# A change to a kernel

A Trainium2 kernel in Tile. Each change is traced through the code before it is run; then its result is given, and at the end why.

## The inputs

From the reference program:

~~~python
D_MODEL = 1024
BATCH = 1
SEQ = 1024
DEPTH = 1
CHUNK = 64
Q_BLOCK = 128
MEM_LEN = 256
EPS = 1e-6
MLA_HEADS = 4
MLA_Q_RANK = 256
MLA_KV_RANK = 128
MLA_NOPE = 64
MLA_ROPE = 32
MLA_V = 128
ROPE_THETA = 10000.0
FOX_HEADS = 4
FOX_DIM = 64
CHK_HEADS = 4
CHK_DIM = 64
CHK_LEFT = 8
BAND = (CHK_LEFT + 1) * CHUNK
REL_MAX = 128
REL_SIZE = (CHUNK - 1) + REL_MAX + 1
A_WIDTH = MLA_HEADS * MLA_V
B_WIDTH = FOX_HEADS * FOX_DIM
C_WIDTH = CHK_HEADS * CHK_DIM
MIX_WIDTH = A_WIDTH + B_WIDTH + C_WIDTH
IN_SIZES = (MLA_Q_RANK, MLA_KV_RANK, MLA_ROPE,
            B_WIDTH, B_WIDTH, B_WIDTH, FOX_HEADS,
            C_WIDTH, C_WIDTH, C_WIDTH)
IN_WIDTH = sum(IN_SIZES)
IN_SPLIT_POINTS = tuple(int(v) for v in np.cumsum(IN_SIZES)[:-1])
CROSS_HEADS = 4
CROSS_DIM = 128
CROSS_WIDTH = CROSS_HEADS * CROSS_DIM
FFN_HIDDEN = ((-(-(8 * D_MODEL) // 3) + 255) // 256) * 256
DEPTH_2 = 2
N_A = DEPTH_2 // 2
N_B = DEPTH_2 - N_A
EXPAND = 2
A_WIDTH_2 = EXPAND * D_MODEL
def setup_inputs(seed=0):
    out = dict(first_inputs(seed))
    for name, value in second_inputs(seed + 1).items():
        if name != "x":
            out[name + "_2"] = value
    return out
def setup_inputs(seed=0):
    import zlib
    import numpy as np
    out = dict(_drawn_inputs(seed))
    spreads = {}
    factors = {'norm_cross': 8.0,
     'norm_mem': 8.0,
     'norm_g_2': 4.283,
     'ada_b_2': 3.867,
     'a_scale_2': 3.146,
     'kv_norm_g_2': 8.0,
     'kv_ada_b_2': 8.0,
     'b_sinks_2': 50.548,
     'rel_bias_2': 3.385}
    for name, (base, spread) in spreads.items():
        noise = np.random.default_rng([zlib.crc32(name.encode()), seed]).standard_normal(out[name].shape)
        drawn = base * np.exp(spread * noise) if base else spread * noise
        out[name] = jnp.asarray(drawn.astype(out[name].dtype))
    for name, factor in factors.items():
        out[name] = (out[name] * factor).astype(out[name].dtype)
    return out
~~~

## The kernel

This version passes the check below. Parts that the changes do not touch are left out, as marked.

~~~python
from contextlib import ExitStack, contextmanager, nullcontext
import concourse.bass as bass
import concourse.tile as tile
from concourse import mybir
from concourse._compat import with_exitstack
F32 = mybir.dt.float32
F32R = mybir.dt.float32r
BF16 = mybir.dt.bfloat16
AF = mybir.ActivationFunctionType
ALU = mybir.AluOpType
AX = mybir.AxisListType
PSUM = bass.MemoryType.PSUM
DRAM = bass.MemoryType.DRAM
S = 1024
HW = 512
# ... lines 16 to 29 left out
def run(*gens):
    for g in gens:
        for _ in g:
            pass
def chain(*gens):
    for g in gens:
        yield from g
def weave(main, fill=None, rate=0.0, bg=(), every=1, lower=nullcontext):
    credit, n = 0.0, 0
    bg = list(bg)
# ... lines 40 to 61 left out
def take(g, n):
    for _ in range(n):
        t = next(g, DONE)
        if t is DONE:
            return
        yield t
def mix(main, bg, every=1):
    for n, t in enumerate(main, 1):
# ... lines 70 to 75 stand in the diff
    V, A, G, T = nc.vector, nc.scalar, nc.gpsimd, nc.tensor
    cst = ctx.enter_context(tc.tile_pool(name="cst", bufs=1))
    tmpp = ctx.enter_context(tc.tile_pool(name="tmpp", bufs=3))
    smp = ctx.enter_context(tc.tile_pool(name="smp", bufs=23))
    wp = ctx.enter_context(tc.tile_pool(name="wp", bufs=3))
    dr = ctx.enter_context(tc.tile_pool(name="dr", bufs=1, space=DRAM))
# ... lines 82 to 87 left out
    def on(name, priority=0):
# ... lines 89 to 92 left out
    def tmp(name="tmp"):
        tmps[0] += 1
        second = tmps[0] % 5 in (1, 3) if lane[0] is None else lane[0] == "fill"
        return tmpp.tile([128, 528], F32, tag="tmp2" if second else "tmp", name=name, bufs=2 if second else 3)
    def mmtile(name="mm"):
        return ps_mm.tile([128, HW], F32, tag="mm", name=name)
    turn = [0]
    def wide(name="wd"):
        turn[0] += 1
        return sctile(name) if turn[0] % 5 else mmtile(name)
    def optile(name="op"):
        return ps_op.tile([128, HW], F32, tag="op", name=name)
    def sctile(name="sc"):
        return ps_sc.tile([128, HW], F32, tag="sc", name=name)
    def tptile(name="tp"):
        return ps_tp.tile([128, HW], F32, tag="tp", name=name)
    def small(w=8, name="sm"):
        if lane[0] == "fill":
            return smp.tile([128, 8], F32, tag="sm2", name=name, bufs=8)[:, :w]
# ... lines 112 to 144 stand in the diff
                (G if pool_split[0] else V).tensor_tensor(out=wl[:, sl], in0=raw[:, sl], in1=wh[:, sl].bitcast(F32),
                                                          op=ALU.subtract)
            wtile[key] = (wh, wl)
            wpos[1] += 1
            load_w(wpos[1] + 2)
    def getw(key):
# ... lines 151 to 157 stand in the diff
        for c in range(2):
            plan(("in_v", b, c), I["w_in_v"][b, c])
    plan("ukv", I["w_ukv"], 768)
    plan("uq", I["w_uq"])
# ... lines 162 to 167 left out
    for f in range(2):
        plan(("o_c", f), I["w_o_c"][f])
    for f in range(4):
        plan(("cq", f), I["w_cq"][f])
# ... lines 172 to 192 stand in the diff
        for s in range(2):
            for e in range(2 if (g, s) == (3, 1) else 1):
                plan(("z", g * 4 + s * 2, e), I["a_w_in"][16 + g * 4 + s * 2])
                plan(("z", g * 4 + s * 2 + 1, e), I["a_w_in"][16 + g * 4 + s * 2 + 1])
# ... lines 197 to 212 left out
    def split(h, l, src):
        A.activation(out=h, in_=src, func=AF.Copy)
        V.tensor_tensor(out=l, in0=src, in1=h.bitcast(F32), op=ALU.subtract)
    def gcopy(out, src):
        G.tensor_scalar(out=out, in0=src.bitcast(F32), scalar1=1.0, scalar2=1.0, op0=ALU.mult, op1=ALU.mult)
# ... lines 218 to 227 left out
    def mm3(ps, wh, wl, xh, xl, start, stop):
        ins = T.matmul(ps, lhsT=wh, rhs=xh, start=start, stop=False)
        for p in list(pins):
            p[0] -= 1
            if p[0] < 0:
                pins.remove(p)
                tc.add_manual_dep(ins.ins, p[1].name, mybir.DependencyInfo(
                    mybir.DependencyClass.NoSync, mybir.DependencyReason.DATA), reason="pin")
        T.matmul(ps, lhsT=wl, rhs=xh, start=False, stop=False)
        T.matmul(ps, lhsT=wh, rhs=xl, start=False, stop=stop)
# ... lines 238 to 240 left out
    ident = cst.tile([128, 128], F32, name="ident")
# ... lines 242 to 246 left out
    ada = cst.tile([128, 64], F32, name="ada")
# ... lines 248 to 251 left out
        def __init__(self, n, width=HW, eng=None, scale=None):
            self.n, self.width, self.eng, self.acc = n, width, eng or V, None
            self.scale = scale
        def add(self, a, i=0):
            kw = {} if self.scale is None else {"scale": self.scale(i)}
            if self.acc is None:
                self.acc = tmpp.tile([128, HW], F32, tag="acc", name="acc", bufs=3)[:, :self.width]
# ... lines 259 to 280 left out
        V.tensor_scalar(out=v, in0=ss, scalar1=1.0 / n, scalar2=eps, op0=ALU.mult, op1=ALU.add)
# ... lines 282 to 284 left out
        G.tensor_tensor(out=r, in0=v, in1=half[:, :v.shape[-1]], op=ALU.pow)
# ... lines 286 to 288 left out
        ps = (mmtile if lane[0] == "fill" else tptile)("spr")[:, :w]
# ... lines 290 to 295 left out
        A.activation(out=o, in_=ps, func=AF.Copy)
# ... lines 297 to 299 left out
        (eng or V).tensor_tensor(out=xn, in0=a, in1=r, op=ALU.mult)
# ... lines 301 to 306 left out
    def g_apply(aps, r, gains, X, shifts=None, k0=0):
        for i, a in enumerate(aps):
            apply_norm(a, r, gains(i), X[0][:, k0 + i, :], X[1][:, k0 + i, :], None if shifts is None else shifts(i))
            yield 0.0
    def order(nf, tail=2):
# ... lines 312 to 316 left out
    def g_dense(wsel, seq, kt, X, evac, ps_of=None, k0=0, first=None):
        first = first or (lambda f: wsel(f)[0])
        for f, hf in seq:
            key, off = wsel(f)
            wh, wl = getw(key)
            ps = (ps_of or wide)()
            Xh, Xl = X[hf]
            for k in range(kt):
                sl = slice(off + k * 128, off + (k + 1) * 128)
                mm3(ps, wh[:, sl], wl[:, sl], Xh[:, k0 + k, :], Xl[:, k0 + k, :], k == 0, k == kt - 1)
                if k == kt - 1:
                    evac(f, hf, ps)
                if k == min(1, kt - 1):
                    ahead(first(f))
                yield 0.65
# ... lines 332 to 334 left out
    d_v = dr.tile([8, 128, 512], F32, name="d_v")
    d_bc = dr.tile([4, 128, 384], F32, name="d_bc")
    d_bs = dr.tile([16, 128, 384], F32, name="d_bs")
# ... lines 338 to 343 stand in the diff
    maskb = afix.tile([128, 3, 128], BF16, name="maskb")
    chunkm = afix.tile([128, 128], F32, name="chunkm")
    yap = yast.enter_context(tc.tile_pool(name="yap", bufs=1, side="right"))
    ya = yap.tile([128, 4, S], F32, name="ya")
    keep = keepst.enter_context(tc.tile_pool(name="keep", bufs=1))
    def keep4(name, dt, rows=128):
# ... lines 350 to 360 left out
    X = [(xp.tile([128, 8, HW], F32R, name=f"xih{hf}"), xp.tile([128, 8, HW], F32R, name=f"xil{hf}"))
# ... lines 362 to 383 left out
        V.tensor_tensor(out=rope[0:64, hs(hf)], in0=rope[0:64, hs(hf)], in1=rx[0:64, hs(hf)], op=ALU.mult)
# ... lines 385 to 401 left out
        for hf in range(2):
# ... lines 403 to 419 left out
        mk = pool.tile([128, 3, 128], F32, name="mk")
        nc.sync.dma_start(out=mk, in_=I["k_masks"])
        oh = pool.tile([96, 2, 384], F32, name="oh")
# ... lines 423 to 428 left out
        A.activation(out=ta[0:4], in_=lf, func=AF.Abs)
        yield 0.0
        V.tensor_copy(out=maskb, in_=mk)
        V.tensor_copy(out=chunkm, in_=mk[:, 1, :])
        A.activation(out=ta[0:4], in_=ta[0:4], func=AF.Exp, scale=-1.0)
# ... lines 434 to 437 left out
        A.activation(out=ta[0:4], in_=ta[0:4], func=AF.Ln, bias=one4)
        bv = pool.tile([4, 384], F32, name="bv")
        V.tensor_copy(out=bv, in_=psb[:4, :384])
        V.tensor_scalar(out=bv, in0=bv, scalar1=psb[:4, 0:1], scalar2=None, op0=ALU.subtract)
        nc.sync.dma_start(out=d_bc, in_=bv.rearrange("h (o t) -> h o t", o=1).to_broadcast([4, 128, 384]))
        yield 0.0
        V.scalar_tensor_tensor(out=ta[0:4], in0=lf, scalar=0.0, in1=ta[0:4], op0=ALU.min, op1=ALU.subtract)
        V.tensor_scalar(out=ta[0:4], in0=ta[0:4], scalar1=-1.0, scalar2=None, op0=ALU.mult)
        V.tensor_tensor_scan(out=lf, data0=one4.to_broadcast([4, S]), data1=ta[0:4], initial=0.0, op0=ALU.mult, op1=ALU.add)
# ... lines 447 to 469 left out
    with tc.tile_pool(name="ring", bufs=1) as ring:
# ... lines 471 to 489 left out
        run(weave(g_dense(inw, [(3, 0), (3, 1)], 8, X, evac_in), bg=[gm], every=2))
    seq = [(f, hf) for f in range(4, 12) for hf in range(2)]
    with tc.tile_pool(name="aset", bufs=1) as aset:
# ... lines 493 to 500 left out
        for i, (ps, o, bias) in enumerate(segs):
# ... lines 502 to 515 left out
        for i, (ps, o, _) in enumerate(segs):
# ... lines 517 to 522 left out
        V.reciprocal(out=sm[:, 0:1], in_=sm[:, 0:1])
        G.tensor_scalar(out=p[:, :K], in0=p[:, :K], scalar1=sm[:, 0:1], scalar2=1.0, op0=ALU.mult, op1=ALU.mult)
    def g_attend(pool, rows, scores, maxes, exps, norm, items_after, live_max, head=None, ptb=2):
        groups, tpend, ppend, pmax, pexp = [], None, None, None, None
        r, u, live = 0, 0, 0
# ... lines 528 to 597 left out
        tiles, bg = {}, [None, None]
# ... lines 599 to 636 left out
        A.activation(out=t[a, :w], in_=ps[b, :w], func=AF.Copy)
        V.tensor_tensor(out=dst, in0=ps[a, :w], in1=t[a, :w], op=ALU.add)
    yb, yc = ya[:, 0:2, :], ya[:, 2:4, :]
    with tc.tile_pool(name="at", bufs=1, side="right") as at:
# ... lines 641 to 766 left out
                    t[seq[i]] = tmpp.tile([128, HW], F32, tag="acc", name="xt", bufs=3)
                    nc.sync.dma_start(out=t[seq[i]], in_=src[:, f, hs(hf)])
            load(0)
            def evac(f, hf, ps):
                load(seq.index((f, hf)) + 1)
                x_ = t.pop((f, hf))
                V.tensor_tensor(out=x_, in0=x_, in1=ps, op=ALU.add)
                nc.sync.dma_start(out=dst[:, f, hs(hf)], in_=x_)
# ... lines 775 to 815 left out
        def scores64(ps, h, qs, ks, more=()):
# ... lines 817 to 888 left out
        def g_fill():
# ... lines 890 to 894 left out
            Y = ysplit()
# ... lines 896 to 901 left out
            Y = ysplit()
# ... lines 903 to 913 left out
        Y = ysplit()
        gy = g_ynorm(yc, 2, 6, Y)
        run(weave(fill, bg=[gy], every=2))
# ... lines 917 to 936 stand in the diff
            self.gate, self.raw = gate, raw
        def __call__(self, f, hf, ps):
            if self.gate is None:
# ... lines 940 to 948 left out
        A.activation(out=X[hf][0][:, f, :], in_=xt(f, hf), func=AF.Copy, scale=gains(f))
        V.scalar_tensor_tensor(out=X[hf][1][:, f, :], in0=xt(f, hf), scalar=gains(f),
                               in1=X[hf][0][:, f, :].bitcast(F32), op0=ALU.mult, op1=ALU.subtract)
    def g_raw_split(hf, gains, X):
        for f in range(8):
            raw_split(f, hf, gains, X)
            yield 0.0
    def g_norm(nm, hf, gains, X, shifts=None):
        r = nm.rstd()
        yield 0.0
        yield from g_apply([xt(k, hf) for k in range(8)], r, gains, X, shifts)
    seqA, seqB = [(f, 0) for f in range(8)], [(f, 1) for f in range(8)]
    owc = lambda f: (("o_c", f // 4), (f % 4) * 256)
    X = [Xtile(), Xtile()]
    gn = lambda i: vc("norm_cross", i)
    res, rq = Residual(eng=G, raw=lambda f, hf: raw_split(f, hf, gn, X)), []
    oc0 = lambda f: ("o_c", 0)
    run(g_dense(owc, seqA, 2, Y, res, wide, first=oc0))
    slack[:] = P_QA
    rq.append(res.nm[0].rstd())
    run(g_dense(owc, seqB, 2, Y, res, wide, first=oc0))
# ... lines 970 to 972 left out
    with tc.tile_pool(name="cr", bufs=1) as cr:
# ... lines 974 to 1024 left out
            def norm(row, st):
                pt, sm = st
                V.reciprocal(out=sm, in_=sm)
                for e in range(2):
                    G.tensor_scalar(out=pt[:, e, :], in0=pt[:, e, :], scalar1=sm[:, e:e + 1], scalar2=1.0,
                                    op0=ALU.mult, op1=ALU.mult)
# ... lines 1031 to 1054 left out
        run(g_dense(cqw, [(0, 0), (1, 0), (0, 1), (1, 1)], 8, X, evac_q, first=lambda f: ("cq", 0)))
# ... lines 1056 to 1064 left out
        res = Residual()
        coA = g_dense(cow[0], seqA, 4, Xo, res, mmtile)
        run(weave(g_cross_half(1, Xo[1]), coA, 0.75))
        run(coA)
# ... lines 1069 to 1084 stand in the diff
            yield 0.0
            yield 0.0
            psb = tptile("psb")
            T.matmul(psb[:16, :384], lhsT=oh[0:32, 384:400], rhs=oh[0:32, 0:384], start=True, stop=True)
            yield 1.0
            bv = mk[0:16, 0:384]
# ... lines 1091 to 1103 stand in the diff
            for k in range(8):
                raw = raws.pop(k)
                if k == 0:
                    tc.keep_in_program_order(
                        V.tensor_scalar(out=acc, in0=raw, scalar1=cact[:, 0:1], scalar2=None, op0=ALU.mult))
                else:
                    V.scalar_tensor_tensor(out=acc, in0=raw, scalar=cact[:, k:k + 1], in1=acc,
# ... lines 1111 to 1175 stand in the diff
            V.scalar_tensor_tensor(out=ada[:, so:so + 8], in0=ada[:, so:so + 8], scalar=1.0, in1=vc(gname, gi, 8),
                                   op0=ALU.add, op1=ALU.mult)
        sums = [(Norm(1024), Norm(1024, eng=G, scale=lambda i: vc("final_norm", i))) for _ in range(2)]
        gg = smp.tile([128, 8], F32, tag="gg", name="gg", bufs=1)
        V.tensor_tensor(out=gg, in0=vc("final_norm", 0, 8), in1=ada[:, 8:16], op=ALU.mult)
        def add_sums(f, hf, ps):
# ... lines 1182 to 1184 left out
        def g_two_norms(hf, Xo, x5):
            slack[:] = P_TB if hf else P_TA
            v = [mean(nm.total(), 1024, e) for nm, e in zip(sums[hf], (EPS, 0.0))]
            V.scalar_tensor_tensor(out=v[1], in0=v[0], scalar=EPS, in1=v[1], op0=ALU.mult, op1=ALU.add)
            r2 = spread(power(v[1]))
            x5.append(power(v[0]))
            yield 0.0
            yield from g_apply([xt(k, hf) for k in range(8)], r2, lambda i: gg[:, i:i + 1], Xo,
                               lambda i: ada[:, i:i + 1])
        def g_x5(hf, x5):
            r1 = spread(x5[hf])
            yield 0.0
            for k in range(8):
# ... lines 1198 to 1207 stand in the diff
        Ph = pl.tile([128, 4, S], F32R, name="Ph")
        Pl = pl.tile([128, 4, S], F32R, name="Pl")
        carry = pl.tile([128, 4, 16], F32, name="carry")
        def evac_u(win, f, hf, ps):
            u = tmp("u")
            if hf == 0:
                V.memset(u[:, 0:16], 0.0)
            else:
                V.tensor_copy(out=u[:, 0:16], in_=carry[:, f, :])
            A.activation(out=u[:, 16:528], in_=ps, func=AF.Copy)
            if hf == 0:
                V.tensor_copy(out=carry[:, f, :], in_=u[:, 512:528])
            src, step, lo = u, 1, 17 - win
            while step < win:
                d = tmp("pd")
                lo += step
                V.tensor_tensor(out=d[:, lo - 1:528], in0=src[:, lo - 1:528], in1=src[:, lo - 1 - step:528 - step],
                                op=ALU.add)
                src = d
                step *= 2
            if hf == 0:
                V.tensor_tensor(out=src[:, 16:16 + win], in0=src[:, 16:16 + win], in1=cnt[:, 0:win], op=ALU.mult)
                V.tensor_scalar(out=src[:, 16:16 + win], in0=src[:, 16:16 + win], scalar1=float(win), scalar2=None,
                                op0=ALU.mult)
            V.scalar_tensor_tensor(out=u[:, 16:528], in0=src[:, 16:528], scalar=1.0 / win, in1=u[:, 16:528],
                                   op0=ALU.mult, op1=ALU.subtract)
            split(Ph[:, f, hs(hf)], Pl[:, f, hs(hf)], u[:, 16:528])
# ... lines 1235 to 1262 left out
        gate = Residual(norm=False, gate=lambda f: ada[:, 16 + f:17 + f])
# ... lines 1264 to 1273 left out
        for g in range(4):
# ... lines 1275 to 1278 left out
            gu = g_dense(lambda f: (("u", g * 4 + f), 0), useq, 8, X, lambda f, hf, ps: evac_u(win, f, hf, ps), wide,
                         first=(lambda f: ("u", 0 if f < 2 else f)) if g == 0 else None)
# ... lines 1281 to 1284 left out
            for s in range(2):
                last = (g, s) == (3, 1)
                Y = [pl.tile([128, 2, 2, HW], F32R, tag=f"Y{e}", name="Y") for e in "hl"]
                for e, halves in enumerate(((0,), (1,)) if last else ((0, 1),)):
# ... lines 1289 to 1291 left out
                    gz = g_dense(lambda f: (("z", g * 4 + s * 2 + f, e), 0), zseq, 8, X, evac_z, wide)
                    gy = chain(g_group(g, s, e, halves, Y),
                               g_aout(g, s, e, [(f, hf) for hf in halves for f in range(8)], Y, rg if last else gate))
# ... lines 1295 to 1301 stand in the diff
    pool_split[0] = True
    kv = ctx.enter_context(tc.tile_pool(name="kv", bufs=1))
    k1 = [kv.tile([128, S], F32R, name=f"k1{i}") for i in range(2)]
# ... lines 1305 to 1311 left out
        A.activation(out=k1[0][0:64, hs(hf)], in_=ps[0:64], func=AF.Copy)
        A.activation(out=k1[1][64:128, hs(hf)], in_=ps[64:128], func=AF.Copy)
        V.tensor_tensor(out=k2[0][0:64, hs(hf)], in0=ps[0:64], in1=k1[0][0:64, hs(hf)].bitcast(F32), op=ALU.subtract)
        V.tensor_tensor(out=k2[1][64:128, hs(hf)], in0=ps[64:128], in1=k1[1][64:128, hs(hf)].bitcast(F32), op=ALU.subtract)
# ... lines 1316 to 1320 left out
        A.activation(out=vt[hf], in_=ps, func=AF.Copy)
    def v_tokens(hf):
        tp = tptile("vtp")
# ... lines 1324 to 1326 left out
        t4 = slice(4 * hf, 4 * hf + 4)
        src = tp.rearrange("p (t h d) -> p t h d", t=4, h=2)
        A.activation(out=vv[:, t4, :, 0:64], in_=src, func=AF.Copy)
        V.tensor_tensor(out=vv[:, t4, :, 64:128], in0=src, in1=vv[:, t4, :, 0:64].bitcast(F32), op=ALU.subtract)
    r[1] = rg.nm[1].rstd()
    kw = lambda f: ("kv_k", 0)
    vw = lambda f: ("kv_v", 0)
# ... lines 1334 to 1340 stand in the diff
        hl = lambda t: (slice(64, 128), slice(0, 64)) if t >= 4 else (slice(0, 64), slice(64, 128))
        def evac_sq(t, hf, ps):
            hi, lo = hl(t)
# ... lines 1344 to 1351 left out
            zs_[t, hf] = tmpp.tile([128, HW], F32, tag="acc", name="zs", bufs=3)
# ... lines 1353 to 1357 left out
        def g_q(t, hf, first=None):
# ... lines 1359 to 1426 left out
            def get():
                if b % 2 == 0:
                    opt["o"] = optile("ops")
                return opt["o"]
# ... lines 1431 to 1452 left out
        gate = Residual(norm=False, gate=lambda f: ada[:, 40 + f:41 + f])
# ... lines 1454 to 1486 left out
                    next(stream)
                bst_load(t + 1)
        stream = g_stream()
# ... lines 1490 to 1496 stand in the diff
        run(g_q(0, 1), g_z(0, 1))
        run(weave(g_attend(sw, [(t, b) for t in range(8) for b in range(8)], s_scores, s_max, s_exp, s_norm, s_items, 4,
                           s_head),
                  stream, 2.0))
        run(stream)
        gate = Residual(gate=lambda f: ada[:, 40 + f:41 + f])
# ... lines 1503 to 1505 left out
        def g_fin(hf):
# ... lines 1507 to 1509 left out
            for k in range(8):
                t = tmp("fo")[:, :HW]
                V.scalar_tensor_tensor(out=t, in0=xt(k, hf), scalar=vc("final_g_2", k), in1=r, op0=ALU.mult, op1=ALU.mult)
                nc.sync.dma_start(out=out[:, k, hs(hf)], in_=t)
                yield 0.0
# ... lines 1515 to 1522 stand in the diff
    f32 = np.float32
    r = {}
    def ft(w, kt=None):
        K, F = w.shape
        return w.reshape(K // 128, 128, F // 128, 128).transpose(2, 1, 0, 3).reshape(F // 128, 128, K)
    def rows(w):
        return w.reshape(-1, 128, w.shape[1])
# ... lines 1530 to 1549 left out
    def several(w, n):
        return w.reshape(-1, n, 128, w.shape[2]).transpose(0, 2, 1, 3).reshape(-1, 128, n * w.shape[2])
    r["w_o_a"] = several(wo[:, :, 0:512], 2)
    r["w_o_b"] = several(wo[:, :, 512:768], 4)
    r["w_o_c"] = several(wo[:, :, 768:1024], 4)
    r["w_cq"] = ft(a["w_cq"][0])
# ... lines 1556 to 1562 stand in the diff
    gw = a["a_w_group_2"][0].reshape(4, 4, 128, 2, 2, 128)
    r["a_w_group"] = gw.transpose(0, 3, 2, 4, 1, 5).reshape(8, 128, 1024)
    r["a_w_out"] = rows(a["a_w_out_2"][0])
    r["w_kv_k"] = ft(a["w_kv_2"][:, :128])[0]
# ... lines 1567 to 1572 left out
    for n, (o, wd) in VCOLS.items():
# ... lines 1574 to 1592 left out
    oh = (np.arange(192)[:, None] == idx[None, :])
# ... lines 1594 to 1604 left out
def kernel(**inputs):
# ... lines 1606 to 1610 left out
    for name, a in _layout(inputs).items():
        arrays[f"in_{name}"] = a
        aps[name] = nc.dram_tensor(f"in_{name}", a.shape, F32, kind="ExternalInput").ap()
# ... lines 1614 to 1616 left out
    res = _run(nc, [arrays], core_ids=[0]).results[0]["out_0"]
    return _np.ascontiguousarray(res.transpose(2, 1, 0).reshape(1, S, 1024))
~~~

## The check

Each version is built for the chip and then run in the instruction-level simulator with its race detector on. The run must end, and the outputs must be finite and agree with the reference within bounds. A version can fail by a data race, a semaphore race, a deadlock, NaN or inf, wrong values, a read of memory that it has not written, or a refusal by the build. The simulator fills memory that was never written with NaN and refuses most reads of bytes that still belong to an earlier tile. Tile gives a tile its slot at its first write; tiles of one tag take their slots in the order in which the code first writes them, while other ready work may be reordered; a deadlock over slots is found when the kernel is built. The race detector takes semaphore waits and drains, with what follows from them, as order. Queue order serves between TensorE's matmuls and transposes, except in the row-tile case below; on another engine it does not order a compute instruction's write after an earlier compute instruction's read, whatever the distance. It also counts as data races, when nothing orders them, two engines on one PSUM bank and 32-partition quadrant, reads included; two matmuls from different row tiles of one tiling mode into one bank and quadrant; and two Pool instructions in which different Q7 cores both read or both write the same 16 partitions, the cores being counted from each operand's start partition. A wait on an engine's compute instruction covers its earlier compute instructions. Most reads of SBUF or PSUM bytes last written under another tensor's name are refused, padding included.

## Change 1, to the kernel above

~~~diff
--- before.py
+++ after.py
@@ -70,6 +70,11 @@
         yield t
         if n % every == 0:
             next(bg, None)
+class Tiles:
+    def __init__(self, tiles):
+        self.t = tiles
+    def __getitem__(self, i):
+        return self.t[i[1]][:, i[2]]
 @with_exitstack
 def tile_net(ctx: ExitStack, tc: tile.TileContext, I: dict, out: bass.AP):
     nc = tc.nc
@@ -112,33 +117,92 @@
         return smp.tile([128, 8], F32, tag="sm", name=name)[:, :w]
     def hs(hf):
         return slice(hf * HW, (hf + 1) * HW)
-    wlist, widx, wraw, wtile = [], {}, {}, {}
-    wpos = [0, 0]
-    wown = {}
-    def plan(key, src, n=1024, own=None):
+    wlist, widx, wraw, wtile, wring = [], {}, {}, {}, []
+    wpos, ring_n, sums = [0, 0], [0, 0], {}
+    rawpool = [None]
+    def plan(key, src, n=1024):
         widx[key] = len(wlist)
-        wlist.append((key, src, n, own))
+        wlist.append((key, src, n, None))
+        ring_n[0] += 1
+        ring_n[1] = 0
+        wring.append(ring_n[0])
+    def plan_fast(name, srcs, n):
+        seq = [(0, "A11")]
+        for i in range(len(srcs)):
+            seq += [(i, o) for o in ("A12", "S2", "S1", "S3")]
+            if i + 1 < len(srcs):
+                seq.append((i + 1, "A11"))
+            seq += [(i, "A22"), (i, "S4")]
+        for i, o in seq:
+            widx[name, i, o] = len(wlist)
+            wlist.append(((name, i, o), srcs[i], n, o))
+            if ring_n[1] == 0:
+                ring_n[0] += 1
+            ring_n[1] = (ring_n[1] + 1) % 2
+            wring.append(ring_n[0])
     def pieces(key):
         return 2 if key in (("in", 0), ("in", 1), ("in", 2)) else 1
+    def load_fast(name, i):
+        if (name, i) in wraw or (name, i, "A11") not in widx:
+            return
+        _, src, n, _ = wlist[widx[name, i, "A11"]]
+        raws = []
+        for e in range(2):
+            raws.append(wp.tile([128, 1024], F32, tag="wraw", name="wraw", bufs=2) if e == 0 else
+                        rawpool[0].tile([128, 1024], F32, tag="sraw", name="sraw", bufs=2))
+            nc.sync.dma_start(out=raws[e][:, :2 * n], in_=src[e])
+        wraw[name, i] = raws
     def load_w(upto):
         while wpos[0] < min(upto, len(wlist)):
-            key, src, n, _ = wlist[wpos[0]]
-            raw = wp.tile([128, 1024], F32, tag="wraw", name="wraw", bufs=2)
-            for i in range(0, n, n // pieces(key)):
-                nc.sync.dma_start(out=raw[:, i:i + n // pieces(key)], in_=src[:, i:i + n // pieces(key)])
-            wraw[key] = raw
+            key, src, n, op = wlist[wpos[0]]
+            if op is not None:
+                if rawpool[0] is None:
+                    return
+                load_fast(*key[:2])
+            else:
+                raw = wp.tile([128, 1024], F32, tag="wraw", name="wraw", bufs=2)
+                for i in range(0, n, n // pieces(key)):
+                    nc.sync.dma_start(out=raw[:, i:i + n // pieces(key)], in_=src[:, i:i + n // pieces(key)])
+                wraw[key] = raw
             wpos[0] += 1
-    pool_split = [False]
+    pool_split, half_tile = [False], [None]
+    def fast_operand(key, n):
+        name, i, o = key
+        r = wraw[name, i]
+        blk = {"A11": r[0][:, :n], "A12": r[0][:, n:2 * n], "A21": r[1][:, :n], "A22": r[1][:, n:2 * n]}
+        def made(what):
+            if (name, i, what) not in sums:
+                a, op, b = {"S1": ("A21", ALU.add, "A22"), "S2": ("S1", ALU.subtract, "A11"),
+                            "S3": ("A11", ALU.subtract, "A21"), "S4": ("A12", ALU.subtract, "S2")}[what]
+                a, b = [made(x) if x in ("S1", "S2") else blk[x] for x in (a, b)]
+                t = rawpool[0].tile([128, HW], F32, tag="ws", name="ws", bufs=4)[:, :n]
+                V.tensor_tensor(out=t, in0=a, in1=b, op=op)
+                sums[name, i, what] = t
+            return sums[name, i, what]
+        return blk[o] if o in blk else made(o)
     def split_w(upto):
         while wpos[1] < min(upto, len(wlist)):
+            key, src, n, op = wlist[wpos[1]]
+            if op is not None and rawpool[0] is None:
+                return
             load_w(wpos[1] + 2)
-            key, src, n, own = wlist[wpos[1]]
+            first = wpos[1] == 0 or wring[wpos[1]] != wring[wpos[1] - 1]
+            if first:
+                half_tile[0] = [wp.tile([128, 1024], F32R, tag=t, name=t) for t in ("wh", "wl")]
+            wh, wl = half_tile[0]
+            if op is not None:
+                o = 0 if first else 512
+                raw = fast_operand(key, n)
+                wh, wl = wh[:, o:o + n], wl[:, o:o + n]
+                A.activation(out=wh, in_=raw, func=AF.Copy)
+                V.tensor_tensor(out=wl, in0=raw, in1=wh.bitcast(F32), op=ALU.subtract)
+                wtile[key] = (wh, wl)
+                wpos[1] += 1
+                if op == "A12":
+                    load_fast(key[0], key[1] + 1)
+                load_w(wpos[1] + 2)
+                continue
             raw = wraw.pop(key)
-            if own is not None:
-                wh, wl = wown[own](), wown[own]()
-            else:
-                wh = wp.tile([128, 1024], F32R, tag="wh", name="wh")
-                wl = wp.tile([128, 1024], F32R, tag="wl", name="wl")
             for i in range(0, n, n // pieces(key)):
                 sl = slice(i, i + n // pieces(key))
                 A.activation(out=wh[:, sl], in_=raw[:, sl], func=AF.Copy)
@@ -151,7 +215,10 @@
         split_w(widx[key] + 1)
         return wtile[key]
     def ahead(key):
-        split_w(widx[key] + 3)
+        i = widx[key]
+        while i < len(wlist) and wring[i] <= wring[widx[key]] + 2:
+            i += 1
+        split_w(i)
     for f in range(12):
         plan(("in", f), I["w_in_f"][f])
     for b in range(2):
@@ -172,21 +239,14 @@
     for e in range(2):
         for f in range(4):
             plan(("co", f, e), I["w_co"][f])
-    NCH = 11
-    def plan_down(c):
-        for jj in range(2):
-            plan(("down", 2 * c + jj), I["w_down"][2 * c + jj])
-    for c in range(NCH):
-        for jj in range(2):
-            j = 2 * c + jj
-            plan(("gate", j), I["w_gu"][j])
-            plan(("up", j), I["w_gu"][22 + j])
-            if j == 20:
-                plan(("down", 18), I["w_down"][18], own="ff")
-        if 1 <= c < NCH - 1:
-            plan_down(c - 1)
-    for j in range(19, 22):
-        plan(("down", j), I["w_down"][j], own="ff" if j < 21 else None)
+    plan(("gate", 0), I["w_gu"][0])
+    plan(("up", 0), I["w_gu"][22])
+    plan_fast("gu", [(I["w_gu"][j], I["w_gu"][22 + j]) for j in range(1, 22)], 512)
+    for c in range(3):
+        plan_fast(f"dn{c}", [(I["w_down_s"][c, f], I["w_down_s"][c, f + 1]) for f in range(0, 8, 2)], 384)
+    for e in range(2):
+        for f in range(4):
+            plan(("dt", f, e), I["w_down_t"][f])
     for g in range(4):
         for f in range(4):
             plan(("u", g * 4 + f), I["a_w_in"][g * 4 + f])
@@ -338,6 +398,9 @@
     d_o = dr.tile([8, 128, S], F32, name="d_o")
     d_x = dr.tile([128, 8, S], F32, name="d_x")
     d_y1 = dr.tile([128, 8, S], F32, name="d_y1")
+    d_h = dr.tile([9, 7, 128, HW], F32, name="d_h")
+    d_ht = dr.tile([4, 2, 128, HW], F32, name="d_ht")
+    NV = 20
     fixst, yast, keepst, xist = [ExitStack() for _ in range(4)]
     afix = fixst.enter_context(tc.tile_pool(name="afix", bufs=1, side="right"))
     bct = afix.tile([128, 4, 256], F32, name="bct")
@@ -917,20 +980,17 @@
         run(gy)
     yast.close()
     fixst.close()
-    xst, xres = ExitStack(), ExitStack()
-    Xp = xst.enter_context(tc.tile_pool(name="Xp", bufs=1, side="right"))
-    xpool = xres.enter_context(tc.tile_pool(name="xpool", bufs=1, side="right"))
-    x = xpool.tile([128, 8, S], F32, name="x")
-    for hf in range(2):
-        for q in range(4):
-            nc.sync.dma_start(out=x[:, 2 * q:2 * q + 2, hs(hf)], in_=d_x[:, 2 * q:2 * q + 2, hs(hf)])
-    slot = [0]
-    def Xtile(i=None):
-        if i is None:
-            i, slot[0] = slot[0] % 2, slot[0] + 1
-        return tuple(Xp.tile([128, 8, HW], F32R, tag=f"X{e}{i}", name=f"X{e}") for e in "hl")
+    ust = ExitStack()
+    up = ust.enter_context(tc.tile_pool(name="up", bufs=1, side="right"))
+    def utile(name, dt=F32R):
+        return up.tile([128, HW], dt, tag="u", name=name, bufs=48)
+    xs = {(k, hf): utile("x", F32) for hf in range(2) for k in range(8)}
+    for (k, hf), t in xs.items():
+        nc.sync.dma_start(out=t, in_=d_x[:, k, hs(hf)])
+    def Xtile():
+        return tuple(Tiles([utile(f"X{e}") for _ in range(8)]) for e in "hl")
     def xt(k, hf):
-        return x[:, k, hs(hf)]
+        return xs[k, hf]
     class Residual:
         def __init__(self, norm=True, gate=None, eng=None, raw=None):
             self.nm = [Norm(1024, eng=eng), Norm(1024, eng=eng)] if norm else None
@@ -1069,16 +1129,24 @@
         X = [Xtile(), None]
         gf = lambda i: vc("norm_ffn", i)
         slack[:] = P_FA
+        def spill(f, hf):
+            nc.sync.dma_start(out=d_x[:, f, hs(hf)], in_=xt(f, hf))
+        for f in range(8):
+            spill(f, 0)
+        res.raw = spill
         rf = [res.nm[0].rstd(), None]
         run(weave(g_dense(cow[1], seqB, 4, Xo, res), bg=[g_raw_split(0, gf, X)], every=4))
         X[1] = Xtile()
         slack[:] = P_FB
         rf[1] = res.nm[1].rstd()
-    with tc.tile_pool(name="ff", bufs=2) as ff:
-        cact = ff.tile([128, 8], F32, name="cact", bufs=1)
+    with tc.tile_pool(name="ff", bufs=1) as ff:
+        rawpool[0] = ff
+        def vtile2(name, dt=F32):
+            return ff.tile([128, HW], dt, tag="v", name=name, bufs=NV)
+        cact = ff.tile([128, 8], F32, name="cact")
         A.activation(out=cact, in_=vc("c_2", 0, 8), func=AF.Silu)
         def g_sliding_bias():
-            oh, mk = [ff.tile([128, 1024], F32, tag="wide", name=n, bufs=6) for n in ("ohs", "mks")]
+            oh, mk = vtile2("ohs"), vtile2("mks")
             nc.sync.dma_start(out=oh[0:32, 0:384], in_=I["k_ohs"])
             nc.sync.dma_start(out=oh[0:32, 384:400], in_=I["rel_bias_2"])
             nc.sync.dma_start(out=mk[0:16, 0:384], in_=I["k_mks"])
@@ -1091,13 +1159,13 @@
             V.tensor_tensor(out=bv, in0=psb[:16, :384], in1=bv, op=ALU.add)
             nc.sync.dma_start(out=d_bs, in_=bv.rearrange("h (o t) -> h o t", o=1).to_broadcast([16, 128, 384]))
             yield 0.0
-        def g_modulation(ch):
-            acc = ff.tile([128, 1024], F32, tag="wide", name="aacc", bufs=6)
+        def g_modulation(ch, h):
+            acc = vtile2("aacc")
             raws = {}
             def load(k):
                 if k < 8:
-                    raws[k] = ff.tile([128, 1024], F32, tag="wide", name="araw", bufs=6)
-                    nc.sync.dma_start(out=raws[k], in_=I["ada_w"][ch, k])
+                    raws[k] = vtile2("araw")
+                    nc.sync.dma_start(out=raws[k], in_=I["ada_w"][ch, k, :, h * HW:(h + 1) * HW])
             load(0)
             load(1)
             yield 0.0
@@ -1111,65 +1179,212 @@
                                            op0=ALU.mult, op1=ALU.add)
                 load(k + 2)
                 yield 0.0
-            for h in range(2):
-                tp = tptile("adt")
-                for j in range(4):
-                    T.transpose(tp[:, j * 128:(j + 1) * 128], acc[:, (4 * h + j) * 128:(4 * h + j + 1) * 128], ident)
-                yield 0.4
-                V.tensor_reduce(out=ada[:, ch * 8 + h * 4:ch * 8 + h * 4 + 4],
-                                in_=tp.rearrange("p (a b) -> p a b", a=4), op=ALU.add, axis=AX.X)
+            tp = tptile("adt")
+            for j in range(4):
+                T.transpose(tp[:, j * 128:(j + 1) * 128], acc[:, j * 128:(j + 1) * 128], ident)
+            yield 0.4
+            V.tensor_reduce(out=ada[:, ch * 8 + h * 4:ch * 8 + h * 4 + 4],
+                            in_=tp.rearrange("p (a b) -> p a b", a=4), op=ALU.add, axis=AX.X)
+            yield 0.0
+        RIGHT = {"A11": "B11", "S2": "T2", "S3": "T3", "A22": "T4", "A12": "B21", "S1": "T1", "S4": "B22"}
+        def right_sums(b, eng):
+            b["T1"], b["T2"] = vtile2("T1"), vtile2("T2")
+            eng.tensor_tensor(out=b["T1"], in0=b["B12"], in1=b["B11"], op=ALU.subtract)
+            eng.tensor_tensor(out=b["T2"], in0=b["B22"], in1=b["T1"], op=ALU.subtract)
+            eng.tensor_tensor(out=b["B12"], in0=b["B22"], in1=b["B12"], op=ALU.subtract)
+            b["T3"] = b.pop("B12")
+        def g_fast(name, npair, nk, R, evac, done=None):
+            bank = {}
+            def product(i, o):
+                wh, wl = getw((name, i, o))
+                if o == "A11":
+                    bank[i, "X"] = sctile("fx")
+                elif o == "A12":
+                    bank[i, "Y"] = mmtile("fy") if i % 2 else optile("fy")
+                elif o == "S1":
+                    bank[i, "Z"] = sctile("fz")
+                b = {"A12": "Y", "S1": "Z", "S4": "Z"}.get(o, "X")
+                ps, new = bank[i, b], o in ("A11", "A12", "S1")
+                rh, rl = R[RIGHT[o]]
+                for k in range(nk):
+                    sl = slice(k * 128, (k + 1) * 128)
+                    T.matmul(ps, lhsT=wh[:, sl], rhs=rh[k], start=new and k == 0, stop=False, skip_group_check=not new)
+                    T.matmul(ps, lhsT=wl[:, sl], rhs=rh[k], start=False, stop=False, skip_group_check=not new)
+                    T.matmul(ps, lhsT=wh[:, sl], rhs=rl[k], start=False, stop=k == nk - 1, skip_group_check=not new)
+                    if k == 0:
+                        ahead((name, i, o))
+                evac(i, o, ps)
+                if o in ("A12", "A22", "S4"):
+                    del bank[i, b]
+                if done is not None:
+                    done(i, o)
+                return 0.65 * nk
+            yield product(0, "A11")
+            for i in range(npair):
+                for o in ("A12", "S2", "S1", "S3"):
+                    yield product(i, o)
+                if i + 1 < npair:
+                    yield product(i + 1, "A11")
+                for o in ("A22", "S4"):
+                    yield product(i, o)
+        def g_gu0(H):
+            sg = {}
+            def evac_g(f, hf, ps):
+                sg[hf] = tmp("sg")[:, :HW]
+                V.tensor_tensor(out=sg[hf], in0=ps, in1=rf[hf], op=ALU.mult)
+                A.activation(out=sg[hf], in_=sg[hf], func=AF.Silu)
+            def evac_u(f, hf, ps):
+                H[hf] = vtile2("H")
+                V.tensor_tensor(out=sg[hf], in0=sg[hf], in1=ps, op=ALU.mult)
+                V.tensor_tensor(out=H[hf], in0=sg[hf], in1=rf[hf], op=ALU.mult)
+            for hf in range(2):
+                yield from g_dense(lambda f: (("gate", 0), 0), [(0, hf)], 8, X, evac_g, wide, first=lambda f: ("gate", 0))
+                yield from g_dense(lambda f: (("up", 0), 0), [(0, hf)], 8, X, evac_u, wide, first=lambda f: ("gate", 0))
+        R = {}
+        def put(o, k, src):
+            h, l = [vtile2("R", F32R) if o == "B21" else utile("R") for _ in range(2)]
+            R.setdefault(o, ([], []))
+            R[o][0].append(h)
+            R[o][1].append(l)
+            split(h, l, src)
+        def norm(k, hf):
+            V.scalar_tensor_tensor(out=xt(k, hf), in0=xt(k, hf), scalar=gf(k), in1=rf[hf], op0=ALU.mult, op1=ALU.mult)
+        bs = [{"B11": xt(k, 0), "B21": xt(k + 4, 0), "B12": xt(k, 1), "B22": xt(k + 4, 1)} for k in range(4)]
+        def g_operands0():
+            for k in range(8):
+                norm(k, 0)
+                if k >= 4:
+                    put("B21", k, xt(k, 0))
                 yield 0.0
-        def g_gu(c, H):
-            for jj in range(2):
-                j = 2 * c + jj
-                sg = {}
-                def evac_g(f, hf, ps):
-                    sg[hf] = tmp("sg")[:, :HW]
-                    if j == 0:
-                        V.tensor_tensor(out=sg[hf], in0=ps, in1=rf[hf], op=ALU.mult)
-                    A.activation(out=sg[hf], in_=sg[hf] if j == 0 else ps, func=AF.Silu)
-                def evac_u(f, hf, ps):
-                    V.tensor_tensor(out=sg[hf], in0=sg[hf], in1=ps, op=ALU.mult)
-                    if j == 0:
-                        V.tensor_tensor(out=sg[hf], in0=sg[hf], in1=rf[hf], op=ALU.mult)
-                    split(H[0][:, jj, hf, :], H[1][:, jj, hf, :], sg[hf])
-                for part in ((((0, 0),), ((0, 1),)) if c == 0 else (((0, 0), (0, 1)),)):
-                    yield from g_dense(lambda f: (("gate", j), 0), part, 8, X, evac_g, wide, first=lambda f: ("gate", j))
-                    yield from g_dense(lambda f: (("up", j), 0), part, 8, X, evac_u, wide,
-                                       first=lambda f: ("gate" if c == 0 else "up", j))
-        wown["ff"] = lambda: ff.tile([128, 1024], F32R, tag="wide", name="wown", bufs=6)
-        def g_down(c, seq, evac, n=1):
-            w = [getw(("down", 2 * c + j)) for j in range(2 * n)]
-            for f, hf in seq:
-                sl = slice(f * 128, (f + 1) * 128)
-                ps = wide()
-                for j in range(2 * n):
-                    H = Hs[c + j // 2]
-                    mm3(ps, w[j][0][:, sl], w[j][1][:, sl], H[0][:, j % 2, hf, :], H[1][:, j % 2, hf, :],
-                        j == 0, j == 2 * n - 1)
-                evac(f, hf, ps)
-                ahead(("down", 2 * c + (0 if n == 1 else 2 * n - 1)))
-                yield 1.3 * n
-        def Htile():
-            return (ff.tile([128, 2, 2, HW], F32R, tag="Hh", name="Hh"), ff.tile([128, 2, 2, HW], F32R, tag="Hl", name="Hl"))
+        def g_operands1():
+            for k in range(4):
+                put("B11", k, xt(k, 0))
+                yield 0.0
+            for k in range(4):
+                norm(k, 1)
+                norm(k + 4, 1)
+                yield 0.0
+                right_sums(bs[k], G)
+                put("T2", k, bs[k]["T2"])
+                yield 0.0
+        def g_operands2():
+            for o in ("T1", "T3", "T4", "B22"):
+                for k in range(4):
+                    if o == "T4":
+                        G.tensor_tensor(out=bs[k]["B21"], in0=bs[k]["B21"], in1=bs[k]["T2"], op=ALU.subtract)
+                    put(o, k, bs[k]["B21" if o == "T4" else o])
+                    yield 0.0
+        BLK = ("B11", "B21", "T2", "T1", "T3", "T4", "B22")
+        hold, Hlast = {}, {}
+        def hidden(j, H):
+            hold[j] = H
+            if j >= 18:
+                for hf in range(2):
+                    nc.sync.dma_start(out=d_ht[j - 18, hf], in_=H[hf])
+            elif j % 2:
+                a, b = hold.pop(j - 1), hold.pop(j)
+                blk = {"B11": a[0], "B12": a[1], "B21": b[0], "B22": b[1]}
+                for n in ("B11", "B21", "B22"):
+                    nc.sync.dma_start(out=d_h[j // 2, BLK.index(n)], in_=blk[n])
+                t4 = vtile2("T4")
+                right_sums(blk, G)
+                G.tensor_tensor(out=t4, in0=blk["B21"], in1=blk["T2"], op=ALU.subtract)
+                blk["T4"] = t4
+                for n in ("T1", "T2", "T3", "T4"):
+                    nc.sync.dma_start(out=d_h[j // 2, BLK.index(n)], in_=blk[n])
+        ev = {}
+        def evac_gu(i, o, ps):
+            if o in ("A11", "S2", "S3"):
+                ev[i, o] = t = tmp("ev")[:, :HW]
+                A.activation(out=t, in_=ps, func=AF.Copy)
+                if o == "S3":
+                    ev[i, "C22"] = c = tmp("c22")[:, :HW]
+                    V.tensor_tensor(out=c, in0=ev.pop((i, "Z")), in1=ev.pop((i, "S3")), op=ALU.add)
+            elif o == "S1":
+                ev[i, "Z"] = ps
+            elif o in ("A12", "S4"):
+                c = ev[i, "g0" if o == "A12" else "g1"] = vtile2("H")
+                V.tensor_tensor(out=c, in0=ps, in1=ev.pop((i, "A11" if o == "A12" else "S2")), op=ALU.add)
+                A.activation(out=c, in_=c, func=AF.Silu)
+                if o == "S4":
+                    G.tensor_tensor(out=c, in0=c, in1=ev.pop((i, "C22")), op=ALU.mult)
+                    hidden(i + 1, [ev.pop((i, "g0")), ev.pop((i, "g1"))])
+            else:
+                V.tensor_tensor(out=ev[i, "g0"], in0=ev[i, "g0"], in1=ps, op=ALU.mult)
+        mods = chain(g_sliding_bias(), *[g_modulation(ch, h) for ch in range(8) for h in range(2)])
+        H0 = [None, None]
+        run(g_raw_split(1, gf, X))
+        gu0 = g_gu0(H0)
+        for g in (g_operands0(), g_operands1()):
+            run(weave(take(gu0, 16), bg=[g]))
+        run(gu0)
+        hidden(0, H0)
+        run(g_operands2())
+        run(mix(g_fast("gu", 21, 4, R, evac_gu), mods, 1))
+        run(mods)
+        R.clear()
+        for k, hf in xs:
+            xs[k, hf] = utile("x", F32)
+            nc.sync.dma_start(out=xs[k, hf], in_=d_x[:, k, hs(hf)])
         add = Residual(norm=False)
-        mods = chain(g_sliding_bias(), *[g_modulation(ch) for ch in range(8)])
-        Hs = []
-        for c in range(NCH):
-            Hs.append(Htile())
-            if c == 0:
-                gu = g_gu(c, Hs[c])
-                run(g_raw_split(1, gf, X))
-                run(take(gu, 16))
-                for hf in range(2):
-                    gr = g_apply([xt(k, hf) for k in range(8)], rf[hf], gf, X[hf])
-                    run(weave(take(gu, 16), bg=[gr], every=2))
-                run(gu)
-            else:
-                run(mix(g_gu(c, Hs[c]), mods, 5))
-            if 1 <= c < NCH - 1:
-                run(mix(g_down(c - 1, seqA + seqB, add), mods, 3))
-        run(mods)
+        NSL = 3
+        stage = {}
+        def fetch(c, o):
+            stage[c, o] = []
+            for q in range(NSL):
+                t = vtile2("hr")
+                nc.sync.dma_start(out=t, in_=d_h[c * NSL + q, BLK.index(o)])
+                stage[c, o].append(t)
+        def place(c, o, Rc):
+            Rc[o] = ([], [])
+            for t in stage.pop((c, o)):
+                h, l = [vtile2("R", F32R) if o in ("T1", "B22") else utile("R") for _ in range(2)]
+                split(h, l, t)
+                Rc[o][0].append(h)
+                Rc[o][1].append(l)
+        def evac_dn(i, o, ps):
+            f = 2 * i
+            for k, hf in {"A11": ((f, 0),), "A12": ((f, 0),), "S2": ((f, 1),), "S4": ((f, 1),), "S1": (),
+                          "S3": ((f + 1, 1),), "A22": ((f + 1, 0),)}[o]:
+                V.tensor_tensor(out=xt(k, hf), in0=xt(k, hf), in1=ps, op=ALU.add)
+            if o == "S1":
+                V.tensor_tensor(out=xt(f + 1, 1), in0=xt(f + 1, 1), in1=ps, op=ALU.add)
+        ORD = [RIGHT[o] for o in ("A11", "A12", "S2", "S1", "S3", "A22", "S4")]
+        Rs = [{} for _ in range(3)]
+        fetch(0, ORD[0])
+        fetch(0, ORD[1])
+        for n, b in enumerate(ORD):
+            place(0, b, Rs[0])
+            if n + 2 < 7:
+                fetch(0, ORD[n + 2])
+        Ht = [None, None]
+        def fetch_tail(n):
+            t = vtile2("hr")
+            nc.sync.dma_start(out=t, in_=d_ht[n % 4, n // 4])
+            stage["t", n] = t
+        def place_tail(n):
+            h, l = utile("Ht"), utile("Ht")
+            split(h, l, stage.pop(("t", n)))
+            if Ht[n // 4] is None:
+                Ht[n // 4] = (Tiles([]), Tiles([]))
+            Ht[n // 4][0].t.append(h)
+            Ht[n // 4][1].t.append(l)
+        for c in range(3):
+            def done(i, o, c=c):
+                n = ORD.index(RIGHT[o])
+                if i < 3:
+                    if c < 2 and (i, o) in ((2, "S2"), (2, "S3")):
+                        fetch(c + 1, ORD[0 if o == "S2" else 1])
+                    return
+                if c < 2:
+                    place(c + 1, ORD[n], Rs[c + 1])
+                    if n + 2 < 7:
+                        fetch(c + 1, ORD[n + 2])
+                elif n < 4:
+                    for m in (2 * n, 2 * n + 1):
+                        fetch_tail(m)
+                        place_tail(m)
+            run(g_fast(f"dn{c}", 4, NSL, Rs[c], evac_dn, done))
         V.tensor_tensor(out=ada[:, 0:48], in0=ada[:, 0:48], in1=vc("ada_b_2", 0, 48), op=ALU.add)
         V.tensor_tensor(out=ada[:, 48:64], in0=ada[:, 48:64], in1=vc("kv_ada_b_2", 0, 16), op=ALU.add)
         for (so, gname, gi) in ((8, "norm_g_2", 0), (32, "norm_g_2", 8), (56, "kv_norm_g_2", 0)):
@@ -1198,10 +1413,12 @@
                 V.scalar_tensor_tensor(out=xt(k, hf), in0=xt(k, hf), scalar=vc("final_norm", k), in1=r1,
                                        op0=ALU.mult, op1=ALU.mult)
                 yield 0.0
-        run(g_down(9, seqA, add_sums, 2))
+        tail = [lambda f, e=e: (("dt", f // 2, e), (f % 2) * 512) for e in range(2)]
+        run(g_dense(tail[0], seqA, 4, Ht, add_sums))
         X, x5 = [Xtile(), None], []
-        run(weave(g_down(9, seqB, add_sums, 2), bg=[g_two_norms(0, X[0], x5)]))
+        run(weave(g_dense(tail[1], seqB, 4, Ht, add_sums), bg=[g_two_norms(0, X[0], x5)], every=2))
         X[1] = Xtile()
+        rawpool[0] = None
     with tc.tile_pool(name="pl", bufs=1) as pl:
         cnt = pl.tile([128, 16], F32, name="cnt")
         nc.sync.dma_start(out=cnt, in_=I["k_cnt"])
@@ -1295,7 +1512,7 @@
                     if last and e == 1:
                         r = [rg.nm[0].rstd(), None]
                         run(gz)
-                        XA, XL = Xtile(0), Xtile(1)
+                        XA, XL = Xtile(), Xtile()
                         run(weave(gy, bg=[g_two_inputs(0, r, ((XA, 56, 48), (XL, 32, 24)))]))
                     else:
                         run(gz, gy)
@@ -1334,7 +1551,7 @@
     kw0 = lambda f: "kv_k"
     X = [XA, None]
     run(g_dense(kw, [(0, 0)], 8, X, evac_k, first=kw0), g_dense(vw, [(0, 0)], 8, X, evac_v, first=kw0))
-    XB = Xtile(0)
+    XB = Xtile()
     X = [XL, XB]
     with tc.tile_pool(name="sw", bufs=1) as sw:
         qs_, zs_ = {}, {}
@@ -1490,7 +1707,7 @@
         bst_load(0)
         run(weave(g_q(0, 0, "kv_k"), bg=[g_two_inputs(1, r, ((XB, 56, 48),))]))
         run(g_dense(kw, [(0, 1)], 8, X, evac_k, first=kw0), g_dense(vw, [(0, 1)], 8, X, evac_v, first=kw0))
-        X[1] = XB = Xtile(0)
+        X[1] = XB = Xtile()
         run(weave(g_z(0, 0), bg=[g_two_inputs(1, r, ((XB, 32, 24),))]))
         v_tokens(0)
         v_tokens(1)
@@ -1515,8 +1732,7 @@
         run(g_out(0))
         run(mix(g_out(1), g_fin(0), 4))
         run(g_fin(1))
-    xres.close()
-    xst.close()
+    ust.close()
 def _layout(inp):
     import numpy as np
     a = {k: np.asarray(v) for k, v in inp.items()}
@@ -1556,7 +1772,10 @@
     r["w_ckv"] = ft(a["w_ckv"][0])
     r["w_co"] = several(ft(a["w_co"][0]), 2)
     r["w_gu"] = ft(a["w_gu"][0])
-    r["w_down"] = rows(a["w_down"][0])
+    wd = ft(a["w_down"][0]).reshape(8, 128, 22, 128)
+    r["w_down_s"] = np.stack([np.concatenate([wd[:, :, 6 * c + e:6 * c + 6:2] for e in range(2)], axis=2)
+                              for c in range(3)]).reshape(3, 8, 128, 768)
+    r["w_down_t"] = several(wd[:, :, 18:].reshape(8, 128, 512), 2)
     aw = np.concatenate([a["ada_w_2"][0], a["ada_w_2"][1], a["kv_ada_w_2"]], axis=1)
     r["ada_w"] = aw.reshape(8, 128, 8, 1024).transpose(2, 0, 1, 3)
     r["a_w_in"] = ft(a["a_w_in_2"][0])
~~~

### Trace

1. Diff in order.
- `Tiles`: a list of [128,512] tiles indexed like `X[:, k, :]`.
- Weight ring: `plan_fast`, `wring`, two operands per `wh`/`wl` pair (3 buffers each); raw tags `wraw` (2), `sraw` (2), `ws` (4).
- `ahead`: fills up to ring entry +2.
- Plans: gate/up 0 plain, `gu` 21 pairs, `dn0..2` 4 pairs each, `dt` plain.
- DRAM: `d_h`, `d_ht`; `NV = 20`.
- Pool `up`: tag `u`, 48 tiles of 2 KiB; it holds `x`, every `Xtile` and most of `R`.
- `spill` writes x back to `d_x`.
- Pool `ff`: tag `v`, 20 tiles, for H, sums, modulation and `R["B21"]`.
- `g_fast`: three PSUM accumulators per pair.
- Operand builders `g_operands0/1/2`, then `hidden`, `evac_gu`, `evac_dn`, `fetch`/`place`, the tail.
- `_layout`: `w_down_s`, `w_down_t`.
- Later `Xtile(0)` becomes `Xtile()`; one pool is closed.

2. Is the algebra right? S1=A21+A22, S2=S1-A11, S3=A11-A21, S4=A12-S2; T1=B12-B11, T2=B22-T1, T3=B22-B12, T4=B21-T2. Bank X runs A11·B11, +S2·T2, +S3·T3, +A22·T4. With T4 negated against the usual form, the last sum is C21. Bank Z holds S1·T1 and then adds S4·B22. `evac_gu` forms C11 = X(A11)+Y, C12 = X(S2)+Z, C22 = X(S3)+Z read before S4. `evac_dn` adds the same sums into x. The formulas agree.

3. Weight ring. `gu` has 21·7 = 147 entries, so its last operand, S4 of pair 20, shares a ring entry with `dn0`'s A11 (columns 512..895, inside 1024). `g_fast` asks for products in the same sequence as `plan_fast`. Pair i+2's raw load comes at or after A12(i+1), which follows S4(i), so two raw slots suffice. `ws`: four per pair in the order S1, S2, S3, S4, each reused one pair later, after its reads. No fault here.

4. PSUM. `start` is true only on the first matmul into X, Y and Z; later products add with it false. Each tile is a full 2 KiB bank, so no other group's `first_mm` clears its written bits, and the Trainium skill's PSUM page allows a synchronised read in the middle of a group. At most X(i), Z(i) and X(i+1) are live in `sc`; the depth of that pool is in a left-out line, so nothing rests on it.

5. Scratch rotation. `tmp` spreads any five successive calls over the five slots of its two tags. `evac_gu` takes four per pair: S2(0) is the second call, is last read at S4(0) after the fifth, and its slot is not needed before the seventh. That holds.

6. Tag `v`, 20 slots. During the operand build: H0 takes 2, `B21` takes 8 (4 k × h,l), T1 and T2 take 8, so 18. In `g_fast`: 8 for B21, 4 H, 3 for T1/T2/T4, and 3 for modulation (acc and two raws), so 18. It fits.

7. Tag `u`, 48 slots, up to the end of `gu0`. x holds 16, X[0] 16, X[1] 16: exactly 48. `g_operands0` puts only B21, which goes to `v`. `g_operands1` starts after the 16 steps of half 0, so X[0] is free. It puts B11 (8 tiles) and T2 (8 tiles): at most 16 + 16 + 16 = 48. It fits.

8. Tag `u` in `g_operands2`: do the remaining four operands fit? The loop is `for o in ("T1", "T3", "T4", "B22")`, and `put` takes `vtile2("R", F32R) if o == "B21" else utile("R")`, so each operand takes 8 `u` slots.
- Free at entry: X[1] gives 16. The four `xt(k,0)`, k=0..3, were last read by `right_sums` and `put("B11")`, giving 4. Total 20.
- T1: sources are the `v` tiles `b["T1"]`. 20 − 8 = 12, no x tile freed.
- T3: sources are `xt(k,1)`, k=0..3, in place of B12. 12 − 8 + 4 = 8.
- T4: sources are `xt(k+4,0)`. The first trip takes 2 and frees 1; after four, 8 − 8 + 4 = 4.
- B22: sources are `xt(k+4,1)`, also `u` tiles. k=0: 4 − 2 + 1 = 3. k=1: 3 − 2 + 1 = 2. k=2: 2 − 2 + 1 = 1. k=3: two needed, one free.

9. Can the missing slot appear? The last trip is `split(h, l, xt(7,1))`: `A.activation(out=h, in_=src...)` takes the one free slot, then `V.tensor_tensor(out=l, in0=src, in1=h...)` is the first write of `l`. That instruction itself reads `xt(7,1)`, so that slot cannot be released before it, yet it needs a slot to write. The other 47 slots hold 40 tiles of B11, T2, T1, T3 and T4, and 7 of B22. All of those are read by `g_fast("gu", 21, ...)`, whose calls come after `run(g_operands2())`, and for every pair up to 20. `R.clear()` comes later still.

10. Cross-check by total: six operands in `u` are 6·4·2 = 48 tiles, all alive until the products run, plus the source of the last split: 49 against `bufs=48`. Could the scheduler pull products ahead? The last reads of B11 belong to A11(20), and those of the others to later products of pair 20. S4 of pair 0 needs all of B22, and its C12 result and the later slots follow on that. T1, T2 and the rest are all read again in pair 20, after pair 0's S4. No reordering frees a slot. The wait is closed on itself.

11. Remaining places, briefly. The `dn` stage: x 16 plus five `u` operands of 6 tiles makes 46 in `u`; `v` holds 12 R tiles plus at most three staged operands of 3. `place(c+1, ...)` follows the last product that uses the old operand, so it fits. `w_down_s` puts even hidden blocks first and odd ones second, matching `hidden`'s B11/B21. `spill(f, 0)` runs before `norm` overwrites x, and the reload reads `d_x` under its own name.

12. Weighing. The algebra, PSUM use, raw ring and `v` count close. The `u` count does not: the last `put("B22", 3, ...)` needs a 49th slot while all 48 are held by tiles read later or by that same instruction. This holds on every schedule and is met while slots are assigned at build. The expected outcome is a deadlock over the slots of tag `u`.

Verdict before the run: it deadlocks (chance of passing: 5 in 100).

### Result

The version deadlocked.

~~~text
DeadlockException: Deadlock detected!
Tile R_8392 (needed by I-8394, InstTensorTensor from kernel.py::275) is waiting for a slot of tag 'u' of pool 'up' (bufs=48); all of that tag's slots are held by R_8215, R_8216, R_8222, R_8223, R_8229, R_8230, R_8236, R_8237, R_8253, R_8254, R_8273, R_8274, R_8291, R_8292, R_8308, R_8309, R_8327, R_8328, R_8331, R_8332, R_8335, R_8336, R_8339, R_8340, R_8343, R_8344, R_8347, R_8348, R_8351, R_8352, R_8355, R_8356, R_8360, R_8361, R_8365, R_8366, R_8370, R_8371, R_8375, R_8376, R_8379, R_8380, R_8383, R_8384, R_8387, R_8388, R_8391, x_6514.
Tile sraw_8825 (needed by I-8826, InstDMACopy from kernel.py::153) is waiting for a slot of tag 'sraw' (without tag= or offset=, a tile's tag is its name) of pool 'ff' (bufs=2); all of that tag's slots are held by sraw_8497, sraw_8654.
Tile ev_8680 (needed by I-8681, InstActivation from kernel.py::1299) is waiting for a slot of tag 'tmp' of pool 'tmpp' (bufs=3); all of that tag's slots are held by c22_8516, ev_8469, ev_8536.
Tile wh_8689 (needed by I-8695, InstActivation from kernel.py::197) is waiting for a slot of tag 'wh' (without tag= or offset=, a tile's tag is its name) of pool 'wp' (bufs=3); all of that tag's slots are held by wh_8452, wh_8602, wh_8644.
Tile ws_8827 (needed by I-8828, InstTensorTensor from kernel.py::179) is waiting for a slot of tag 'ws' (without tag= or offset=, a tile's tag is its name) of pool 'ff' (bufs=4); all of that tag's slots are held by ws_8691, ws_8693, ws_8734, ws_8782.
Tile wraw_8974 (needed by I-8975, InstDMACopy from kernel.py::153) is waiting for a slot of tag 'wraw' (without tag= or offset=, a tile's tag is its name) of pool 'wp' (bufs=2); all of that tag's slots are held by wraw_8652, wraw_8823.
If the tiles on a line above must be live at the same time, raise bufs= for their tag or give some of them another tag.
  line 1834, in kernel: with tile.TileContext(nc, schedule_with_timeline_sim=True) as tc:
~~~

## Trying a fix

Steps 8 to 10 found this fault. The first line is `l` of `put("B22", 3, ...)`: R_8392 needs a 49th `u` slot. The 48 holders are 47 R tiles, R_8391 being its `h`, and x_6514, the source that the same `split` reads. `v` has room then.

~~~diff
--- before.py
+++ after.py
@@ -1243,5 +1243,5 @@
         R = {}
         def put(o, k, src):
-            h, l = [vtile2("R", F32R) if o == "B21" else utile("R") for _ in range(2)]
+            h, l = [vtile2("R", F32R) if o == "B21" or (o, k, e) == ("B22", 3, 1) else utile("R") for e in range(2)]
             R.setdefault(o, ([], []))
             R[o][0].append(h)
~~~

Tag `u` now ends the build of operands with 47 R tiles and the last x tile, exactly 48. Tag `v` carries the moved `l`: 9 operand tiles, 4 H, 3 sums and 3 for modulation make 19 of `NV = 20`. No pool grows. The other waits in the message should follow from the missing B22. A hidden second fault in the later `dn` stage or the values is the main risk. Chance of passing: 77 in 100.

The patched version passed the check.

The patched version passed, so every wait in the message is gone, the later `dn` stage is built too, and the values agree with the reference; it was not run on a chip. The patch cures the fault: the last low tile of B22 gets storage of its own. It adds no order on purpose and gives up one spare slot of tag `v`.

## Why change 1 failed

The rule is that Tile gives a tile its slot at its first write, so a source that this same instruction reads still holds its own slot. Before the change, x lay in its own pool `xpool` and the split operands in `Xp`, so no split of x took a slot from the tag of its source. After it, the six operands kept in tag `u` need 48 tiles, and the source of the last split makes 49, so the build's order of instructions cannot be completed.

On a chip. The build stops while the instructions are being ordered, so no program exists and nothing reaches a chip.

The trace in hindsight. The verdict before the run was right. Steps 8 and 9 decided it: free slots run 20, 12, 8, 4, then 3, 2, 1, with two needed.

Step 11 miscounts at "at most three staged operands of 3": `place` pops one operand before `fetch` adds another, so two are staged, 6 tiles. With 12 R tiles that is 18 of 20; three would have made 21, over the limit.

Step 4 left the depth of the `sc` pool open, and step 5 assumes `lane[0]` is None, whose setting is in left-out lines. The patched version, with the same lines there, settles both as far as the check goes.

To carry over. When a change builds new tiles from old ones in one shared tag, count the slots trip by trip up to the last one, and count the source as still held while the last result is first written.
